# A change to a kernel

A Trainium2 kernel in raw Bass. Each change is traced through the code before it is run; then its result is given, and at the end why.

## The inputs

From the reference program:

~~~python
D_MODEL = 1024
BATCH = 1
SEQ = 256
DEPTH = 2
N_HEADS = 16
HEAD_DIM = D_MODEL // N_HEADS
CONV_WIDTH = 31
D_FF = ((8 * D_MODEL // 3) + 127) // 128 * 128
N_EXPERTS = 8
TOP_K = 2
Q_BLOCK = 128
EPS = 1e-6
N_A_LAYERS = (DEPTH + 1) // 2
N_B_LAYERS = DEPTH - N_A_LAYERS
N_DENSE = (DEPTH + 1) // 2
N_MOE = DEPTH // 2
FORGET_BIAS_MEAN = 2.0
DEPTH_2 = 1
HEAD_DIM_2 = 64
MIX_WIDTH = D_MODEL
ATT_HEADS = 8
GDN_HEADS = 8
ATT_WIDTH = ATT_HEADS * HEAD_DIM_2
GDN_WIDTH = GDN_HEADS * HEAD_DIM_2
MOBA_BLOCK = 256
MOBA_TOPK = 3
MOBA_QCHUNK = 32
GDN_CHUNK = 64
CONV_WIDTH_2 = 4
D_FF_2 = 4 * D_MODEL
REL_BUCKETS = 32
REL_MAX_EXACT = 16
REL_MAX_DIST = 128
IN_SIZES = [ATT_WIDTH, ATT_WIDTH, ATT_WIDTH, 3 * GDN_WIDTH, GDN_WIDTH, GDN_HEADS, GDN_HEADS]
IN_COLS = sum(IN_SIZES)
_drawn_inputs = setup_inputs
def setup_inputs(seed=0):
    out = dict(first_inputs(seed))
    for name, value in second_inputs(seed + 1).items():
        if name != "x":
            out[name + "_2"] = value
    return out
def setup_inputs(seed=0):
    import zlib
    import numpy as np
    out = dict(_drawn_inputs(seed))
    spreads = {}
    factors = {}
    for name, (base, spread) in spreads.items():
        noise = np.random.default_rng([zlib.crc32(name.encode()), seed]).standard_normal(out[name].shape)
        drawn = base * np.exp(spread * noise) if base else spread * noise
        out[name] = __import__('jax').numpy.asarray(drawn.astype(out[name].dtype))
    for name, factor in factors.items():
        out[name] = (out[name] * factor).astype(out[name].dtype)
    return out
~~~

## The kernel

This version passes the check below. Parts that the changes do not touch are left out, as marked.

~~~python
from contextlib import ExitStack
import numpy as np
import concourse.bass as bass
from concourse import mybir
F32 = mybir.dt.float32
I32 = mybir.dt.int32
F32R = mybir.dt.float32r
ALU = mybir.AluOpType
ACT = mybir.ActivationFunctionType
AX = mybir.AxisListType.X
P = 128
D = 1024
SEQ = 256
TT = SEQ // P
DC = D // P
# ... lines 16 to 22 left out
EXPERTS = 8
# ... lines 24 to 35 left out
UNIT = 4096
N_WIN, N_WOUT, N_FFN, N_Q, N_KV, N_O = 4, 2, 17, 2, 4, 2
NATIVE = N_WIN + N_WOUT
# ... lines 39 to 41 left out
SPLIT = 3
HALF = UNIT // 2
HALVES = 33
PAIRED = 30
# ... lines 46 to 48 left out
POST0 = N_PRE + EXPERTS * PER_EXPERT
CONST_NAMES = ["ident", "anti", "causal", "blockdecay", "before", "ones", "iota", "tri64", "all64"]
CONST = {n: i * P for i, n in enumerate(CONST_NAMES)}
# ... lines 52 to 59 stand in the diff
                  ("w_dw", TAPS * DC), ("b_dw", DC), ("ln_g", DC), ("ln_b", DC), ("pre_mix", DC),
                  ("pre_mlp", DC), ("conv2", TAPS2 * 12), ("b_f", 1), ("relb", GH)]:
# ... lines 62 to 67 left out
def shape_constants():
# ... lines 69 to 92 left out
    large = exact + (np.log(np.maximum(d, 1).astype(np.float32) / np.float32(exact))
                     / np.float32(np.log(128 / exact)) * np.float32(exact)).astype(np.int32)
    bucket = np.where(d < exact, d, np.minimum(large, BUCKETS - 1))
    bias = np.zeros((BUCKETS, 2 * HK), np.float32)
# ... lines 97 to 102 stand in the diff
        self.full, self.free, self.uses, self.at, self.next = full, free, [0] * 8, {}, 0
    def add(self, name):
        b = self.next
        self.at[name] = (b, self.uses[b])
# ... lines 107 to 109 left out
        self.at[name] = (b, self.uses[b])
# ... lines 111 to 118 left out
def build(nc, dr, out, dbg=None):
    with ExitStack() as ctx:
        def sb(name, cols, dt=F32):
            return ctx.enter_context(nc.sbuf_tensor(name, [P, cols], dt))
        sems = {}
        def S(name):
            if name not in sems:
                sems[name] = ctx.enter_context(nc.semaphore(name))
            return sems[name]
# ... lines 128 to 135 left out
        wl = sb("wl", SPLIT * HALF, F32R)
        x_t = sb("x_t", TT * D)
        h_t, h_r = sb2("h_t", TT * D)
        ht_t, ht_r = sb2("ht_t", DC * SEQ)
        big, big_r = sb2("big", 8192)
        f1, f1_r = sb2("f1", 2048)
        f2, f2_r = sb2("f2", 2048)
        f3, f3_r = sb2("f3", 2048)
        g1 = sb("g1", 2048)
        gb = sb("gb", 2 * D)
        cst = sb("cst", N_CONST)
        vec = sb("vec", N_VEC)
        nar = sb("nar", N_NARROW)
        row = sb("row", N_ROW)
        ss = sb("ss", 16)
# ... lines 151 to 157 stand in the diff
        HT = ht_t[:, :].rearrange("p (c s) -> p c s", c=DC)
        OTS = [ht_t[:, :].rearrange("p (t d) -> p t d", t=TT), f3[:, 0:1024].rearrange("p (t d) -> p t d", t=TT)]
        def C(name, n=P):
            return cst[:, CONST[name]:CONST[name] + n]
# ... lines 162 to 198 left out
        for tt in range(TT):
# ... lines 200 to 218 left out
        for tt in range(TT):
# ... lines 220 to 227 left out
        for tt in range(TT):
            for j in range(3):
                post.add(("tm", tt, j))
        for tt in range(TT):
            post.add(("v2", tt))
        plan_attention(post, 1, GH)
        for tt in range(TT):
# ... lines 235 to 237 left out
        for tt in range(TT):
# ... lines 239 to 241 left out
        for n, tt in (("C0", 0), ("QK", 0), ("QK", 1), ("C0", 1)):
# ... lines 243 to 253 left out
        for tt in range(TT):
# ... lines 255 to 260 left out
        for tt in range(TT):
# ... lines 262 to 270 left out
        for tt in range(TT):
# ... lines 272 to 275 left out
        for tt in range(TT):
# ... lines 277 to 293 left out
        class Chain:
# ... lines 295 to 300 left out
            def go(self, ins):
                self.n += 1
                ins.then_inc(self.sem, 1)
# ... lines 304 to 334 left out
        SUMS = rt[:, 96:128].rearrange("p (t h) -> p t h", t=TT)
        FA = big[:, 5888:5888 + 4 * SEQ].rearrange("p (b s) -> p b s", b=4)
        KT = f1[:, :].rearrange("p (c s) -> p c s", s=SEQ)
        HKBS = [t[:, 1024:2048].rearrange("p (h s) -> p h s", s=SEQ) for t in (f1, f3)]
# ... lines 339 to 345 stand in the diff
        ATEL = f2_r[:, 1024:2048].rearrange("p (b n) -> p b n", b=2)
# ... lines 347 to 352 stand in the diff
        CP = big[:, 6920:6924]
        POSI = rt[:, 0:24].rearrange("p (t i) -> p t i", t=TT)
        GATI = rt[:, 24:48].rearrange("p (t i) -> p t i", t=TT)
# ... lines 356 to 413 left out
        def _(sp):
            sp.dma_start(X, dr["x"].rearrange("(t p) d -> p t d", p=P)).then_inc(S("ld_x"), 16)
            sp.dma_start(cst[:, :], dr["const"]).then_inc(S("ld_const"), 16)
            sp.dma_start(vec[:, :], dr["vec"]).then_inc(S("ld_vec"), 16)
            sp.dma_start(nar[:, :], dr["narrow"]).then_inc(S("ld_narrow"), 16)
            sp.dma_start(row[:, :], dr["rows"].partition_broadcast(P)).then_inc(S("ld_row"), 16)
            sp.dma_start(gb[:, 0:D], dr["gains"][0, :].partition_broadcast(P)).then_inc(S("ld_gb0"), 16)
            sp.dma_start(gb[:, D:2 * D], dr["gains"][1, :].partition_broadcast(P)).then_inc(S("ld_gb1"), 16)
            sp.dma_start(g1[0:BUCKETS, 0:2 * HK], dr["bias"]).then_inc(S("ld_bias"), 16)
            ws = dr["ws"]
            for n in range(N_PRE):
                if n == NATIVE:
                    sp.wait_ge(S("gb0_used"), 2)
                    sp.dma_start(gb[:, 0:D], dr["gains"][4, :].partition_broadcast(P)).then_inc(S("ld_gb0"), 16)
                k = (n - N_PRE) % RAW
                if n >= RAW + NATIVE:
                    sp.wait_ge(S("p_split"), pre_last_half(n - RAW) + 1)
                elif n >= RAW:
                    sp.wait_ge(S("used"), n - RAW + 1)
                cols = HALF if n == NATIVE + N_FFN - 1 else UNIT
                dst = slot(k) if n < NATIVE else raw[:, k * UNIT:(k + 1) * UNIT]
                sp.dma_start(dst[:, 0:cols], ws[n, :, 0:cols]).then_inc(S(f"ld_w{k}"), 16)
            def expert_units(i, e):
                for j in range(LOADS):
                    k = j % RAW
                    gone = 2 * (j - RAW) + 2 + RAW if j >= RAW else j + 1
                    sp.wait_ge(S("split"), i * HALVES + gone)
                    h = 2 * j if j < PAIRED // 2 else j + PAIRED // 2
                    at, cols = h % 2 * HALF, UNIT if h < PAIRED else HALF
# ... lines 443 to 448 stand in the diff
            n_items = sp.value_load(nit[0:1, 0:1], min_val=EXPERTS, max_val=EXPERTS + 3)
            with sp.If(n_items > EXPERTS):
                with sp.Fori(EXPERTS, n_items) as i:
                    e = sp.value_load(nit[0:1, bass.ds(i - (EXPERTS - 1), 1)], min_val=0, max_val=EXPERTS - 1)
                    expert_units(i, e)
            sp.wait_ge(S("h_ready"), 8)
            sp.dma_start(gb[:, 0:D], dr["gains"][2, :].partition_broadcast(P)).then_inc(S("ld_gb0"), 16)
            for n in range(N_POST):
                k = n % RAW
                if n < RAW:
                    sp.wait_ge(S("split"), n_items * HALVES + n + 1)
                else:
                    sp.wait_ge(S("b_split"), 2 * (n - RAW) + 2)
                ins = sp.dma_start(raw[:, k * UNIT:(k + 1) * UNIT], ws[POST0 + n, :, :])
                ins.then_inc(S(f"ld_b{k}" if n else "ld_e0"), 16)
                if n == RAW:
                    sp.wait_ge(S("gb1_used"), 1)
                    sp.dma_start(gb[:, D:2 * D], dr["gains"][3, :].partition_broadcast(P)).then_inc(S("ld_gb1"), 16)
            for tt in range(TT):
                sp.wait_ge(S("y_ready"), tt + 1)
                sp.dma_start(out[tt * P:(tt + 1) * P, :], X[:, tt, :]).then_inc(S("stored"), 16)
            sp.wait_ge(S("stored"), 16 * TT)
        @block.gpsimd
        def _(pool):
            nc.gpsimd.memset(U[:, :, 0:TAPS - 1], 0.0).then_inc(S("pad"), 1)
            pool.wait_ge(S("ld_gb0"), 16)
            pool.wait_ge(S("h_ready"), 2)
            for tt in range(TT):
                nc.gpsimd.tensor_tensor(X[:, tt, :], X[:, tt, :], gb[:, 0:D], ALU.add).then_inc(S("gb0_used"), 1)
            pool.wait_ge(S("x_ffn"), 2)
            nc.gpsimd.memset(big[:, 0:HEADS * SEQ], 0.0).then_inc(S("pad"), 1)
# ... lines 480 to 485 stand in the diff
            nc.gpsimd.memset(g1[:, :], 0.0).then_inc(S("pad"), 1)
            pool.dma_start(dr["scratch"], f1[0:GH, 0:HK]).then_inc(S("hk_out"), 16)
# ... lines 488 to 493 left out
        def norm_act(act, B, u, ready, order, gains):
            for tt in range(TT):
# ... lines 496 to 501 left out
                nc.scalar.activation(ss[:, 4 + tt:5 + tt], ss[:, tt:tt + 1], ACT.Sqrt,
                                     bias=cst[:, EPSCOL:EPSCOL + 1]).then_inc(S("root"), 1)
            if u in split_base:
                for j in range(4):
                    bank = filled(act, B, ("T", u, j))
                    for gname, pair in gains:
                        for c in range(2 * j, 2 * j + 2):
                            src = bank[:, (c % 2) * SEQ:(c % 2 + 1) * SEQ].rearrange("p (t s) -> p t s", t=TT)
                            nc.scalar.activation(pair.hi[:, c], src, ACT.Copy, scale=V(gname, c)).then_inc(S("ht_hi"), 1)
            elif gains:
                transposed(act, B, u, gains, 0)
        def transposed(eng, B, u, gains, half):
            for j in range(half, 4, 2):
                bank = filled(eng, B, ("T", u, j))
                for gname, dst in gains:
                    for c in range(2 * j, 2 * j + 2):
# ... lines 518 to 524 left out
                        ins.then_inc(S("ht_act" if half == 0 else "ht_dve"), 1)
                eng.wait_ge(S("ht_act" if half == 0 else "ht_dve"), ht_count[u] * 4 + (j // 2 + 1) * 2)
                eng.sem_inc(B.free[B.at[("T", u, j)][0]], 1)
        ht_count = {0: 0, 3: 1}
        split_base = {1: 0, 2: DC, 5: 3 * DC, 7: 4 * DC}
        def lows_dve(dve, B, u, gains):
            n = split_base[u]
            for j in range(4):
# ... lines 533 to 535 left out
                for gname, pair in gains:
                    for c in range(2 * j, 2 * j + 2):
                        src = bank[:, (c % 2) * SEQ:(c % 2 + 1) * SEQ].rearrange("p (t s) -> p t s", t=TT)
                        nc.vector.scalar_tensor_tensor(pair.lo[:, c], src, V(gname, c), pair.hi[:, c].bitcast(F32),
                                                       ALU.mult, ALU.subtract).then_inc(S("ht_lo"), 1)
            dve.wait_ge(S("ht_lo"), n)
            for j in range(4):
                dve.sem_inc(B.free[B.at[("T", u, j)][0]], 1)
# ... lines 544 to 560 left out
        def pay(ins):
            if owed:
                ins.then_inc(S(owed.pop()), 1)
            return ins
# ... lines 565 to 572 left out
                        ins = nc.tensor.transpose(bank[:, o:o + P], H[:, tt, c * P:(c + 1) * P], C("ident"))
# ... lines 574 to 580 left out
        def add_four(dve, B, name, done, final):
            for tt in range(TT):
                for c in range(2):
                    bank = filled(dve, B, (name, tt, c))
                    dst = X[:, tt, c * 512:(c + 1) * 512]
# ... lines 586 to 599 left out
        def high_pre(act):
            h = count("high_pre")
            n, part = pre_unit(h)
# ... lines 603 to 607 left out
        def low_pre(dve):
            h = count("low_pre")
            n, part = pre_unit(h)
# ... lines 611 to 613 left out
        def high_post(act):
            h = count("high_post")
            n, part = h // 2, h % 2
# ... lines 617 to 622 left out
        def low_post(dve):
            h = count("low_post")
            n, part = h // 2, h % 2
# ... lines 626 to 654 left out
        def mlp_act(act):
            for s in range(FT2 // 2):
# ... lines 657 to 662 left out
                nc.scalar.activation(two(ATH[:, s % 2]), PRF[:, s % 2, :], ACT.Copy).then_inc(S("m_ath"), 1)
                if s and todo["high_post"] < 2 * N_POST:
                    high_post(act)
        def mlp_dve(dve):
            for s in range(FT2 // 2):
# ... lines 668 to 673 left out
                nc.vector.tensor_tensor(two(ATL[:, s % 2]), PRF[:, s % 2, :], two(ATH[:, s % 2]).bitcast(F32),
                                        ALU.subtract).then_inc(S("m_at"), 1)
                if s and todo["low_post"] < 2 * N_POST:
                    low_post(dve)
        def attention_act(act, B, a, heads, base):
            PR, PT = PRS[a], PTS[a]
            def heads_out(n):
                bank = filled(act, B, ("OT", n))
                nc.scalar.activation(HTK.hi[:, 2 * n:2 * n + 2], bank[:, :].rearrange("p (c t s) -> p c t s", t=TT, s=P),
                                     ACT.Copy).then_inc(S("o_high"), 1)
# ... lines 684 to 710 left out
        def high_part(act, i, h):
# ... lines 712 to 717 left out
            nc.scalar.activation(half_of(wh, h % SPLIT), raw_half(h % HALVES), ACT.Copy).then_inc(S("high"), 1)
        def low_part(dve, i, h):
# ... lines 720 to 737 stand in the diff
            act.wait_ge(S("e_misc"), misc)
            nc.scalar.activation(gathered(HTGH, half), bank[:, :], ACT.Copy).then_inc(S("e_hh"), 1)
        def gather_low(dve, n, half, bank=ps[7]):
            dve.wait_ge(S("e_hh"), n)
            nc.vector.tensor_tensor(gathered(HTGL, half), bank[:, :], gathered(HTGH, half).bitcast(F32),
                                    ALU.subtract).then_inc(S("e_miscfree"), 1)
        def mix_act(act, name):
            for tt in range(TT):
# ... lines 746 to 754 left out
                nc.scalar.activation(ss[:, 4 + tt:5 + tt], ss[:, 12:13], ACT.Sqrt,
                                     bias=cst[:, EPSCOL:EPSCOL + 1]).then_inc(S(name + "_root"), 1)
        def delta_act(act, ch):
# ... lines 758 to 786 left out
            nc.scalar.activation(IDR, C("ident"), ACT.Copy).then_inc(S("nar_high"), 1)
            nc.scalar.activation(BDR, C("blockdecay"), ACT.Copy).then_inc(S("nar_high"), 1)
# ... lines 789 to 846 left out
        def _(act):
# ... lines 848 to 863 left out
            for i in CONV_PE:
# ... lines 865 to 868 left out
                act.sem_inc(S("conv_pe"), 1)
# ... lines 870 to 873 left out
            nc.scalar.activation(MUV, bank[:, 0:SEQ], ACT.Sqrt, scale=1.0 / D, bias=cst[:, EPSCOL:EPSCOL + 1]).then_inc(S("ln_root"), 1)
            act.wait_ge(S("ln_root"), 1)
            act.sem_inc(pre.free[pre.at[("var",)][0]], 1)
# ... lines 877 to 881 left out
            nc.scalar.activation(NH, nar[:, 0:WR], ACT.Copy).then_inc(S("nar_high"), 1)
# ... lines 883 to 895 left out
            nc.scalar.activation(IDA, C("ident"), ACT.Copy).then_inc(S("nar_high"), 1)
            nc.scalar.activation(CAU, C("causal"), ACT.Copy).then_inc(S("nar_high"), 1)
# ... lines 898 to 910 left out
            for tt in range(TT):
                act.wait_ge(S("h_ready"), 7 + tt)
                nc.scalar.activation(GH_[:, tt, :], H[:, tt, :], ACT.Copy).then_inc(S("tok_high"), 1)
            act.wait_ge(S("gap"), 1)
            nc.scalar.activation(rt[:, 60:62], rt[:, 58:60], ACT.Exp).then_inc(S("gap_exp"), 1)
            act.wait_ge(S("ld_e0"), 16)
            act.wait_ge(S("p_used"), todo["high_pre"])
            for h in range(2):
                nc.scalar.activation(half_of(wh, h), raw_half(h), ACT.Copy).then_inc(S("high"), 1)
            for half in range(2):
# ... lines 921 to 926 stand in the diff
                    w = 512 if s < 5 else 256
                    act.wait_ge(S("e_gu"), i * 12 + (2 * s + 1))
                    nc.scalar.activation(SG[:, s % 2, 0:w], ps[s % 2][:, 0:w], ACT.Silu).then_inc(S("e_silu"), 1)
                def tile_t(s):
                    w = 512 if s < 5 else 256
                    act.wait_ge(S("e_tr"), i * 6 + (s + 1))
                    nc.scalar.activation(ATEH[:, s % 2, 0:w], ps[6][:, 0:w], ACT.Copy).then_inc(S("e_ath"), 1)
                def high(*halves):
                    for h in halves:
# ... lines 936 to 942 stand in the diff
                silu(1)
# ... lines 944 to 947 left out
                high(15, 16, 17, 18, 19, 20)
# ... lines 949 to 957 stand in the diff
                silu(5)
# ... lines 959 to 971 stand in the diff
            delta_act(act, ch)
# ... lines 973 to 983 left out
        def attention_dve(dve, ch, B, a, heads, base, beside=None):
# ... lines 985 to 990 left out
            for h in range(heads + 3):
                if h < heads:
# ... lines 993 to 999 left out
                    dve.sem_inc(S("rowmax"), 1)
# ... lines 1001 to 1006 left out
                if h >= 6 and h % 4 == 2:
# ... lines 1008 to 1018 left out
                    dve.sem_inc(S("att_out"), 1)
# ... lines 1020 to 1023 left out
            dve.sem_inc(S("att_done"), 1)
        def route(dve, ch):
# ... lines 1026 to 1051 left out
            dve.sem_inc(S("chosen"), 1)
            nc.vector.tensor_tensor(t2(5), t2(1), t2(0), ALU.subtract).then_inc(S("gap"), 1)
# ... lines 1054 to 1062 left out
            ch(nc.vector.tensor_tensor(GT, GT, EQ, ALU.add))
            bank = filled(dve, pre, ("pos",))
# ... lines 1065 to 1071 stand in the diff
            dve.wait_ge(s, k)
            ch.go(nc.vector.tensor_copy(GATI[:, :, 0:e8], GT))
            ch(nc.vector.tensor_scalar(over, cnt, float(P), None, ALU.is_gt))
            ch(nc.vector.tensor_tensor_scan(rank, rt[:, 320:328], over, 0.0, ALU.mult, ALU.add))
# ... lines 1076 to 1087 left out
            for tt in range(TT):
                ch.go(nc.vector.tensor_reduce(POSI[:, tt, e8:e8 + extra], spread[tt], AX, ALU.add))
                ch.go(nc.vector.tensor_reduce(GATI[:, tt, e8:e8 + extra], spread[2 + tt], AX, ALU.add))
            ch(nc.vector.tensor_reduce(meta[:, 1:1 + extra], spread[4], AX, ALU.add))
# ... lines 1092 to 1108 stand in the diff
        def mix_dve(dve, ch, name, gbn, done):
            dve.wait_ge(S(f"ld_gb{gbn}"), 48 - 16 * gbn)
            for tt in range(TT):
# ... lines 1112 to 1118 left out
                for c in range(2):
                    b, k = post.at[(name, tt, c)]
                    dve.wait_ge(post.free[b], k + 1)
                    dst = X[:, tt, c * 512:(c + 1) * 512]
                    ch(nc.vector.tensor_tensor(dst, dst, M2[:, tt, c * 512:(c + 1) * 512], ALU.add))
                dve.sem_inc(S(done), 1)
        def heads(a):
            return a.rearrange("p t (h d) -> p t h d", d=DH)
        def per_head(a, tt=None):
# ... lines 1128 to 1130 left out
        def delta_dve(dve, ch):
# ... lines 1132 to 1154 left out
            dve.sem_inc(S("ab_ready"), 1)
# ... lines 1156 to 1163 left out
            dve.sem_inc(S("glog"), 1)
# ... lines 1165 to 1209 left out
        def scaled(dve, ch, h):
            if h >= 6:
                return
            tt, part = h // 3, h % 3
# ... lines 1214 to 1355 left out
        def _(dve):
# ... lines 1357 to 1362 left out
            def glu(i):
# ... lines 1364 to 1370 left out
                dve.sem_inc(S("glu"), 1)
            def taps(i, n=TAPS):
# ... lines 1373 to 1385 left out
                if n < TAPS:
# ... lines 1387 to 1391 left out
                    dve.sem_inc(S("conv"), 1)
# ... lines 1393 to 1412 left out
            dve.sem_inc(pre.free[pre.at[("mu",)][0]], 1)
            dve.wait_ge(S("ln_root"), 1)
            ch(nc.vector.reciprocal(MUV, MUV))
            for i in range(DC):
                nc.vector.tensor_tensor(CV[:, i, :], CV[:, i, :], MUV, ALU.mult).then_inc(S("ln_y"), 1)
            dve.wait_ge(S("nar_high"), 1)
            nc.vector.tensor_tensor(nl[:, :], nar[:, 0:WR], NH.bitcast(F32), ALU.subtract).then_inc(S("nar_low"), 1)
            low_pre(dve)
            low_pre(dve)
# ... lines 1422 to 1441 left out
            nc.vector.tensor_tensor(NLL[:, 0:SEQ], NL, NLH[:, 0:SEQ].bitcast(F32), ALU.subtract).then_inc(S("nl_ready"), 1)
            nc.vector.tensor_tensor(NLL[:, SEQ:3 * P], NL[:, 0:P], NLH[:, SEQ:3 * P].bitcast(F32), ALU.subtract).then_inc(S("nl_ready"), 1)
# ... lines 1444 to 1452 left out
            dve.sem_inc(S("split"), 2)
# ... lines 1454 to 1456 left out
            dve.sem_inc(S("split"), 1)
            add_four(dve, pre, "wo", "x_att", None)
            norm_dve(dve, ch, pre, 3, 3, [(None, HT)])
            for tt in range(TT):
# ... lines 1461 to 1464 left out
                nc.vector.tensor_tensor(GL_[:, tt, :], H[:, tt, :], GH_[:, tt, :].bitcast(F32), ALU.subtract).then_inc(S("tok_low"), 1)
            route(dve, ch)
            low_part(dve, 0, 0)
# ... lines 1468 to 1480 stand in the diff
                    dve.wait_ge(S("e_silu"), i * 6 + (s + 1))
                    nc.vector.tensor_tensor(PRD[:, s % 2, 0:w], ps[2 + s % 2][:, 0:w], SG[:, s % 2, 0:w],
                                            ALU.mult).then_inc(S("e_prod"), 1)
                def low(*halves):
                    for h in halves:
                        low_part(dve, i, h)
                def tile_low(s):
                    w = 512 if s < 5 else 256
# ... lines 1489 to 1521 stand in the diff
                low(28, 29, 30)
                tile_low(4)
                low(31)
                product(5)
                gather_low(dve, i * 2 + 3, 0)
                low(32)
                tile_low(5)
                low(33)
                gather_low(dve, i * 2 + 4, 1)
# ... lines 1531 to 1542 stand in the diff
            dve.wait_ge(S("ld_gb1"), 16)
            for tt in range(TT):
                root(dve, ch, tt, 4)
                nc.vector.scalar_tensor_tensor(X[:, tt, :], X[:, tt, :], ss[:, 6 + tt:7 + tt], gb[:, D:2 * D],
                                               ALU.mult, ALU.mult).then_inc(S("x_first"), 1)
            dve.wait_ge(S("x_first"), 2)
            dve.sem_inc(S("gb1_used"), 1)
# ... lines 1550 to 1554 left out
            dve.sem_inc(S("hk_ready"), 1)
# ... lines 1556 to 1565 left out
        def _(pe):
            ident = C("ident")
# ... lines 1568 to 1578 left out
            def half_unit_of(B):
                h = count("half_pre" if B is pre else "half_post")
                pe.wait_ge(S("p_split" if B is pre else "b_split"), h + 1)
# ... lines 1582 to 1604 left out
            def tokens(B, names, pair, c0, begin, end):
# ... lines 1606 to 1616 left out
            def down(B, name, s, steps):
                h, l = (t.rearrange("p (f n) -> p f n", f=2) for t in half_unit_of(B))
                for tt in range(TT):
                    for c in range(2):
                        bank = opened(pe, B, (name, tt, c)) if s == 0 else ps[B.at[(name, tt, c)][0]]
                        cols = slice(c * 512, (c + 1) * 512)
# ... lines 1623 to 1802 left out
            nc.tensor.matmul(bank[:, 0:e8], C("before"), RT[:, 0, :], start=True, stop=True)
            nc.tensor.matmul(bank[:, e8:2 * e8], C("ones"), RT[:, 0, :], start=True, stop=False)
            nc.tensor.matmul(bank[:, e8:2 * e8], C("before"), RT[:, 1, :], start=False, stop=True)
# ... lines 1806 to 1808 left out
            def gather(half, free_from, pg, bank=ps[7]):
                pe.wait_ge(S("e_pg"), pg)
                if free_from is not None:
                    pe.wait_ge(S("e_miscfree"), free_from)
                for c in range(4 * half, 4 * half + 4):
                    for n, (tt, part) in enumerate(((0, GH_), (1, GH_), (0, GL_), (1, GL_))):
                        ins = nc.tensor.matmul(bank[:, (c % 4) * P:(c % 4 + 1) * P], part[:, tt, c * P:(c + 1) * P], PG[:, tt, :],
                                               start=(n == 0), stop=(n == 3))
                        if n == 0:
                            pay(ins)
                ins.then_inc(S("e_misc"), 1)
# ... lines 1820 to 1828 left out
            pe.wait_ge(S("routed"), 1)
            n_items = pe.value_load(nit[0:1, 0:1], min_val=EXPERTS, max_val=EXPERTS + 3)
            with pe.Fori(0, n_items) as i:
# ... lines 1832 to 1837 left out
                def product(bank, n):
                    per = HALF // n
                    for part in range(DC // per):
                        h, l = (t.rearrange("p (c n) -> p c n", c=per) for t in half_unit())
                        for c in range(per):
# ... lines 1843 to 1845 left out
                            if k == 0:
                                pay(first)
                        if part < DC // per - 1:
                            ins.then_inc(S("e_used"), 1)
# ... lines 1850 to 1864 stand in the diff
                    n = 4 if s < 5 else 2
                    pe.wait_ge(S("e_prod"), i * 6 + (s + 1))
                    for t in range(n):
                        ins = nc.tensor.transpose(ps[6][:, t * P:(t + 1) * P], PRD[:, s % 2, t * P:(t + 1) * P], ident)
                        if t == 0:
                            pay(ins)
                    ins.then_inc(S("e_tr"), 1)
# ... lines 1872 to 1877 stand in the diff
                        h, l = (t.rearrange("p (f n) -> p f n", f=2) for t in half_unit())
                        for f in range(2):
                            t = 2 * part + f
                            for c in range(2):
                                cols = slice(c * 512, (c + 1) * 512)
# ... lines 1883 to 1885 left out
                                if t == 0 and c == 0:
                                    pay(first)
                        ins.then_inc(S("e_used"), 1)
# ... lines 1889 to 1922 stand in the diff
            pe.wait_ge(S("ld_bias"), 16)
            bank = opened(pe, post, ("hk",))
# ... lines 1925 to 2134 left out
def lay_out(inp):
# ... lines 2136 to 2139 left out
        at = 0
# ... lines 2141 to 2201 left out
    def cols(name, a):
# ... lines 2203 to 2226 left out
def kernel(**inputs):
    import concourse.bacc as bacc
    from concourse.bass_utils import run_bass_kernel_spmd
    arrays = lay_out({k: np.asarray(v) for k, v in inputs.items()})
# ... lines 2231 to 2236 stand in the diff
    return r.results[0]["out"].reshape(1, SEQ, D)
DEBUG = None
~~~

## The check

Each version is built for the chip and then run in the instruction-level simulator with its race detector on. The run must end, and the outputs must be finite and agree with the reference within bounds. A version can fail by a data race, a semaphore race, a deadlock, NaN or inf, wrong values, a read of memory that it has not written, or a refusal by the build. The simulator fills memory that was never written with NaN and refuses most reads of bytes that still belong to an earlier tile. The race detector takes semaphore waits and drains, with what follows from them, as order. Queue order serves between TensorE's matmuls and transposes, except in the row-tile case below; on another engine it does not order a compute instruction's write after an earlier compute instruction's read, whatever the distance. It also counts as data races, when nothing orders them, two engines on one PSUM bank and 32-partition quadrant, reads included; two matmuls from different row tiles of one tiling mode into one bank and quadrant; and two Pool instructions in which different Q7 cores both read or both write the same 16 partitions, the cores being counted from each operand's start partition. A wait on an engine's compute instruction covers its earlier compute instructions. Most reads of SBUF or PSUM bytes last written under another tensor's name are refused, padding included.

## Change 1, to the kernel above

~~~diff
--- before.py
+++ after.py
@@ -52,8 +52,9 @@
 LEVEL0 = len(CONST_NAMES) * P
 IOTA8 = LEVEL0 + LEVELS * P
 EPSCOL = IOTA8 + EXPERTS
+TOKENS = EPSCOL + 1
 HK = 384
-N_CONST = EPSCOL + 1
+N_CONST = TOKENS + TT
 VEC = {}
 N_VEC = 0
 for _name, _n in [("mix0", DC), ("ffn0", DC), ("mix1", DC), ("kv", DC), ("b_in", 2 * DC),
@@ -97,6 +98,7 @@
     bias[:, 0:HK] = (np.arange(BUCKETS)[:, None] == bucket) & (dist >= 0)
     bias[:, HK:] = np.where(dist >= 0, 0.0, NEG)
     c[:, EPSCOL] = EPS
+    c[:, TOKENS:TOKENS + TT] = np.arange(P)[:, None] + P * np.arange(TT)
     return c, bias
 class Banks:
     def __init__(self, full, free):
@@ -151,7 +153,7 @@
         mid, mid_r = sb2("mid", 512)
         nl = sb("nl", DC * (HEADS + 2 * GH), F32R)
         rt = sb("rt", 512)
-        nit = sb("nit", 8, I32)
+        nit = sb("nit", 12, I32)
         ps = [ctx.enter_context(nc.psum_tensor(f"ps{b}", [P, 512], F32)) for b in range(8)]
         X = x_t[:, :].rearrange("p (t d) -> p t d", t=TT)
         H = h_t[:, :].rearrange("p (t d) -> p t d", t=TT)
@@ -339,7 +341,13 @@
         HTGH = f1_r[:, 0:1024].rearrange("p (c s) -> p c s", s=P)
         HTGL = f1_r[:, 1024:2048].rearrange("p (c s) -> p c s", s=P)
         GH_ = f3_r[:, :].rearrange("p (t d) -> p t d", t=TT)
-        GL_ = h_r[:, :].rearrange("p (t d) -> p t d", t=TT)
+        GL_ = big_r[:, 0:2048].rearrange("p (t d) -> p t d", t=TT)
+        XG = h_t[:, 0:1024].rearrange("p (c n) -> p c n", c=DC)
+        IDX = nit[:, 4:5]
+        SLOT_OF = nit[:, 5:9]
+        YS = big[:, 7168:8192]
+        YG = [t[:, k * D:(k + 1) * D] for t in (big, f3) for k in range(2)]
+        IDG = rt[:, 400:404].rearrange("p (t k) -> p t k", t=TT)
         SG = big[:, 2048:3072].rearrange("p (b n) -> p b n", b=2)
         PRD = big[:, 3072:4096].rearrange("p (b n) -> p b n", b=2)
         ATEH = f2_r[:, 0:1024].rearrange("p (b n) -> p b n", b=2)
@@ -347,6 +355,7 @@
         YSH = big_r[:, 4096:5120]
         YSL = big_r[:, 5120:6144]
         PG = big_r[:, 6144:6400].rearrange("p (t s) -> p t s", t=TT)
+        PGF = big[:, 6144:6400].rearrange("p (t s) -> p t s", t=TT)
         PX = big[:, 6400:6656].rearrange("p (t s) -> p t s", t=TT)
         PTX = big_r[:, 6656:6912]
         GS = big[:, 6912:6913]
@@ -443,6 +452,9 @@
                     sp.dma_start(raw[:, k * UNIT:k * UNIT + cols],
                                  ws[bass.ds(e * PER_EXPERT + (N_PRE + h // 2), 1), :, at:at + cols].rearrange("a p n -> (a p) n"),
                                  ).then_inc(S(f"ld_e{k}"), 16)
+                    if j == 4:
+                        sp.wait_ge(S("e_ysh"), i * 2 + 2)
+                        sp.dma_start(dr["items"][bass.ds(i, 1), :, :].rearrange("a p n -> (a p) n"), YS).then_inc(S("y_out"), 16)
             with sp.Fori(0, EXPERTS) as i:
                 expert_units(i, i)
             sp.wait_ge(S("routed"), 1)
@@ -480,6 +492,29 @@
             pool.wait_ge(S("att_done"), 1)
             nc.gpsimd.memset(PTX.bitcast(F32), 0.0).then_inc(S("pad"), 1)
             nc.gpsimd.memset(GS, 0.0).then_inc(S("pad"), 1)
+            for tt in range(TT):
+                pool.wait_ge(S("h_ready"), 7 + tt)
+                pool.dma_start(dr["tokens"][tt * P:(tt + 1) * P, :], H[:, tt, :]).then_inc(S("rows_out"), 16)
+            pool.wait_ge(S("rows_out"), 16 * TT)
+            pool.wait_ge(S("routed"), 1)
+            n_items = pool.value_load(nit[0:1, 0:1], min_val=EXPERTS, max_val=EXPERTS + 3)
+            with pool.Fori(0, n_items) as i:
+                pool.wait_ge(S("e_idx"), i + 1)
+                pool.sem_inc(S("e_turn"), 1)
+                pool.indirect_dma_start(h_t[:, 0:D], None, dr["tokens"][:, :],
+                                        bass.IndirectOffsetOnAxis(ap=IDX, axis=0)).then_inc(S("e_rows"), 16)
+            pool.wait_ge(S("y_out"), n_items * 16 + 1)
+            pool.sem_inc(S("e_turn"), 1)
+            pool.wait_ge(S("slots"), 1)
+            for n in range(2 * TT):
+                pool.indirect_dma_start(YG[n], None, dr["items"].rearrange("a p n -> (a p) n"),
+                                        bass.IndirectOffsetOnAxis(ap=SLOT_OF[:, n:n + 1], axis=0)).then_inc(S("y_in"), 16)
+            pool.wait_ge(S("y_in"), 16 * 2 * TT)
+            for k in range(2):
+                for tt in range(TT):
+                    if k:
+                        pool.wait_ge(S("x_most"), tt + 1)
+                    nc.gpsimd.tensor_tensor(X[:, tt, :], X[:, tt, :], YG[2 * tt + k], ALU.add).then_inc(S("x_most"), 1)
             pool.wait_ge(S("experts_done"), 2)
             nc.gpsimd.memset(GU_[:, :, 0:TAPS2 - 1], 0.0).then_inc(S("pad"), 1)
             pool.wait_ge(S("hk_ready"), 1)
@@ -720,18 +755,18 @@
             dve.wait_ge(S("high"), i * HALVES + (h + 1))
             nc.vector.tensor_tensor(half_of(wl, h % SPLIT), raw_half(h % HALVES), half_of(wh, h % SPLIT).bitcast(F32),
                                     ALU.subtract).then_inc(S("split"), 1)
-        def item_output(act, i):
+        def item_output(act, i, dst, done):
             act.wait_ge(S("e_used"), i * HALVES + SPLIT)
-            act.wait_ge(S("e_miscfree"), i * 7 + 2)
+            act.wait_ge(S("e_miscfree"), i * 4 + 2)
             for c in range(2):
-                nc.scalar.activation(YSH[:, c * 512:(c + 1) * 512], ps[4 + c][:, :], ACT.Copy,
-                                     scale=GS).then_inc(S("e_ysh"), 1)
-        def output_low(dve, i):
+                nc.scalar.activation(dst[:, c * 512:(c + 1) * 512], ps[4 + c][:, :], ACT.Copy,
+                                     scale=GS).then_inc(S(done), 1)
+        def output_low(dve):
             for c in range(2):
-                dve.wait_ge(S("e_ysh"), i * 2 + (c + 1))
+                dve.wait_ge(S("last_high"), c + 1)
                 cols = slice(c * 512, (c + 1) * 512)
                 nc.vector.scalar_tensor_tensor(YSL[:, cols], ps[4 + c][:, :], GS, YSH[:, cols].bitcast(F32),
-                                               ALU.mult, ALU.subtract).then_inc(S("e_ys"), 1)
+                                               ALU.mult, ALU.subtract).then_inc(S("last_low"), 1)
         def gathered(t, half):
             return t[:, 4 * half:4 * half + 4, :].rearrange("p c s -> p (c s)")
         def gather_act(act, misc, half, bank=ps[7]):
@@ -921,6 +956,7 @@
                 gather_act(act, half + 1, half, ps[6 + half])
             act.wait_ge(S("routed"), 1)
             act.wait_ge(S("pad"), 4)
+            act.sem_inc(S("y_out"), 1)
             n_items = act.value_load(nit[0:1, 0:1], min_val=EXPERTS, max_val=EXPERTS + 3)
             with act.Fori(0, n_items) as i:
                 def silu(s):
@@ -936,7 +972,8 @@
                         high_part(act, i, h)
                 nc.scalar.activation(mid[0:1, 508:509], cst[0:1, 0:1], ACT.Silu).then_inc(S("e_table"), 1)
                 high(2)
-                item_output(act, i)
+                act.wait_ge(S("y_out"), i * 16 + 1)
+                item_output(act, i, YS, "e_ysh")
                 high(3, 4)
                 silu(0)
                 high(5, 6, 7, 8)
@@ -949,9 +986,6 @@
                 silu(3)
                 tile_t(2)
                 high(21, 22, 23, 24, 25, 26)
-                act.wait_ge(S("e_misc"), i * 7 + (2 + 5))
-                nc.scalar.activation(PTX, ps[7][:, 0:SEQ], ACT.Copy).then_inc(S("e_ptx"), 1)
-                nc.scalar.activation(GS, ps[7][:, SEQ:SEQ + 1], ACT.Copy).then_inc(S("e_miscfree"), 1)
                 silu(4)
                 tile_t(3)
                 high(27, 28, 29, 30)
@@ -959,13 +993,15 @@
                 tile_t(4)
                 high(31)
                 high(32)
-                gather_act(act, i * 7 + (2 + 6), 0)
+                gather_act(act, i * 4 + (2 + 3), 0)
                 tile_t(5)
                 high(33)
-                gather_act(act, i * 7 + (2 + 7), 1)
+                gather_act(act, i * 4 + (2 + 4), 1)
                 high(34)
             act.sem_inc(S("b_high"), 2)
-            item_output(act, n_items)
+            item_output(act, n_items, YSH, "last_high")
+            act.wait_ge(S("last_px"), 1)
+            nc.scalar.activation(PTX, ps[7][:, 0:SEQ], ACT.Copy).then_inc(S("last_ptx"), 1)
             norm_act(act, post, 4, "experts_done", 4, None)
             high_post(act)
             norm_act(act, post, 5, "x_first", 5, [("pre_mix", HT1)])
@@ -1065,7 +1101,7 @@
             ch(nc.vector.scalar_tensor_tensor(PV, bank[:, 0:16].rearrange("p (t e) -> p t e", t=TT), 1.0, RT,
                                               ALU.add, ALU.mult))
             ch(nc.vector.tensor_scalar(POSI[:, :, 0:e8], PV, -1.0, None, ALU.add))
-            select(dve, PG, 0, 0, "e_pg", None)
+            select(dve, PG, None, "e_pg", None)
             cnt, over, rank = (rt[:, 288 + 8 * k:296 + 8 * k] for k in range(3))
             ins = nc.vector.tensor_copy(cnt, bank[:, 16:24])
             s, k = let_go(pre, ("pos",), ins)
@@ -1092,17 +1128,31 @@
             ch.go(nc.vector.tensor_scalar(POSI[:, :, e8:e8 + extra], POSI[:, :, e8:e8 + extra], -(1.0 + P), None, ALU.add))
             ch(nc.vector.tensor_copy(nit[:, 0:4], meta))
             dve.sem_inc(S("routed"), 1)
-        def select(dve, dst, i, ahead, done, gate_of):
-            if gate_of is None:
+        def slots_of_tokens(dve, ch):
+            n = EXPERTS + 4
+            AT, IN = (rt[:, 128 + 24 * k:152 + 24 * k].rearrange("p (t i) -> p t i", t=TT) for k in range(2))
+            LAST, TWO = rt[:, 176:176 + n], rt[:, 192:196].rearrange("p (t k) -> p t k", t=TT)
+            BOTH = rt[:, 196:198]
+            item = C("iota")[:, 0:n].unsqueeze(1).to_broadcast([P, TT, n])
+            ch.go(nc.vector.tensor_copy(IDG[:, :, 0], cst[:, TOKENS:TOKENS + TT]))
+            ch.go(nc.vector.scalar_tensor_tensor(AT, item, float(P), POSI, ALU.mult, ALU.add))
+            ch.go(nc.vector.tensor_scalar(LAST, C("iota")[:, 1:1 + n], rt[:, 328:329], None, ALU.is_lt))
+            ch(nc.vector.tensor_scalar(IN, POSI, 0.0, None, ALU.is_ge))
+            ch(nc.vector.scalar_tensor_tensor(IN, POSI, float(P), IN, ALU.is_lt, ALU.mult))
+            ch(nc.vector.tensor_tensor(IN, IN, LAST.unsqueeze(1).to_broadcast([P, TT, n]), ALU.mult))
+            ch(nc.vector.scalar_tensor_tensor(AT, AT, float(P), IN, ALU.add, ALU.mult))
+            ch.go(nc.vector.tensor_reduce(TWO[:, :, 0], AT, AX, ALU.max))
+            ch(nc.vector.tensor_reduce(BOTH, AT, AX, ALU.add))
+            ch(nc.vector.tensor_tensor(TWO[:, :, 1], BOTH, TWO[:, :, 0], ALU.subtract))
+            ch(nc.vector.tensor_copy(SLOT_OF, rt[:, 192:196]))
+            dve.sem_inc(S("slots"), 1)
+        def select(dve, dst, at, done, copied):
+            if at is None:
                 cols = POSI[:, :, 0]
             else:
-                base = gate_of[1]
-                at = i + ahead
-                nc.vector.tensor_copy(CP[:, base:base + 2].unsqueeze(2), POSI[:, :, bass.ds(at, 1)]).then_inc(S("e_cp"), 1)
-                if ahead == 0:
-                    nc.vector.tensor_copy(rt[:, 400:402].unsqueeze(2), GATI[:, :, bass.ds(at, 1)]).then_inc(S("e_cp"), 1)
-                dve.wait_ge(S("e_cp"), i * 3 + (1 if ahead else 3))
-                cols = CP[:, base:base + 2]
+                nc.vector.tensor_copy(CP[:, 0:2].unsqueeze(2), POSI[:, :, bass.ds(at, 1)]).then_inc(S("e_cp"), 1)
+                dve.wait_ge(S("e_cp"), copied)
+                cols = CP[:, 0:2]
             for tt in range(TT):
                 nc.vector.tensor_scalar(dst[:, tt, :], C("iota"), cols[:, tt:tt + 1], None,
                                         ALU.is_equal).then_inc(S(done), 1)
@@ -1468,13 +1518,9 @@
             for half in range(2):
                 gather_low(dve, half + 1, half, ps[6 + half])
             low_part(dve, 0, 1)
+            slots_of_tokens(dve, ch)
             n_items = dve.value_load(nit[0:1, 0:1], min_val=EXPERTS, max_val=EXPERTS + 3)
             with dve.Fori(0, n_items) as i:
-                def scatter(r):
-                    tt, c = r // 2, r % 2
-                    dve.wait_ge(S("e_misc"), i * 7 + (2 + r + 1))
-                    dst = X[:, tt, c * 512:(c + 1) * 512]
-                    nc.vector.tensor_tensor(dst, dst, ps[7][:, :], ALU.add).then_inc(S("e_miscfree"), 1)
                 def product(s):
                     w = 512 if s < 5 else 256
                     dve.wait_ge(S("e_gu"), i * 12 + (2 * s + 2))
@@ -1489,33 +1535,32 @@
                     dve.wait_ge(S("e_ath"), i * 6 + (s + 1))
                     nc.vector.tensor_tensor(ATEL[:, s % 2, 0:w], ps[6][:, 0:w], ATEH[:, s % 2, 0:w].bitcast(F32),
                                             ALU.subtract).then_inc(S("e_at"), 1)
-                low(2)
-                output_low(dve, i)
-                select(dve, PG, i, 1, "e_pg", (i, 0))
-                low(3, 4, 5)
+                nc.vector.tensor_copy(IDG[:, :, 1:2], GATI[:, :, bass.ds(i, 1)]).then_inc(S("e_gate"), 1)
+                low(2, 3, 4, 5)
                 product(0)
                 low(6)
-                scatter(0)
-                select(dve, PX, i, 0, "e_px", (i, 2))
+                dve.wait_ge(S("e_misc"), i * 4 + (2 + 1))
+                dve.wait_ge(S("e_ysh"), i * 2 + 2)
+                nc.vector.tensor_copy(GS, ps[7][:, 0:1]).then_inc(S("e_miscfree"), 1)
+                select(dve, PG, i + 1, "e_pg", i + 1)
                 low(7, 8)
                 tile_low(0)
                 low(9)
                 product(1)
                 low(10)
-                scatter(1)
+                dve.wait_ge(S("e_misc"), i * 4 + (2 + 2))
+                nc.vector.tensor_copy(IDX, ps[7][:, 1:2]).then_inc(S("e_idx"), 1)
+                dve.wait_ge(S("e_idx"), i + 1)
+                dve.sem_inc(S("e_miscfree"), 1)
                 low(11, 12, 13, 14)
                 tile_low(1)
                 low(15)
                 product(2)
-                low(16)
-                scatter(2)
-                low(17, 18, 19, 20)
+                low(16, 17, 18, 19, 20)
                 tile_low(2)
                 low(21)
                 product(3)
-                low(22)
-                scatter(3)
-                low(23, 24, 25, 26)
+                low(22, 23, 24, 25, 26)
                 tile_low(3)
                 low(27)
                 product(4)
@@ -1531,12 +1576,14 @@
                 low(34)
             dve.wait_ge(S("split"), n_items * HALVES + (RAW + 2))
             dve.sem_inc(S("b_split"), 2)
-            output_low(dve, n_items)
+            select(dve, PX, n_items - 1, "last_sel", n_items + 1)
+            output_low(dve)
+            dve.wait_ge(S("x_most"), 2 * TT)
             for r in range(4):
                 tt, c = r // 2, r % 2
                 dve.wait_ge(S("last_full"), r + 1)
                 dst = X[:, tt, c * 512:(c + 1) * 512]
-                nc.vector.tensor_tensor(dst, dst, ps[4 + r][:, :], ALU.add).then_inc(S("last_added"), 1)
+                nc.vector.tensor_tensor(dst, dst, ps[r][:, :], ALU.add).then_inc(S("last_added"), 1)
                 if c:
                     dve.wait_ge(S("last_added"), r + 1)
                     dve.sem_inc(S("experts_done"), 1)
@@ -1850,15 +1897,22 @@
                     ins.then_inc(S("e_gu"), 1)
                     owed.append("e_used")
                 def misc(r):
-                    pe.wait_ge(S("e_miscfree"), i * 7 + (2 + r))
-                def scatter(n):
-                    misc(n)
-                    if n == 0:
-                        pe.wait_ge(S("e_ys"), i * 2 + 2)
-                    for part in (YSH, YSL):
-                        ins = nc.tensor.matmul(ps[7][:, :], PTX[:, (n // 2) * P:(n // 2 + 1) * P],
-                                               part[:, (n % 2) * 512:(n % 2 + 1) * 512], start=part is YSH, stop=part is YSL)
-                        if part is YSH:
+                    pe.wait_ge(S("e_miscfree"), i * 4 + (2 + r))
+                def one_hot(r, pg, k):
+                    misc(r)
+                    pe.wait_ge(S("e_pg"), pg)
+                    for tt in range(TT):
+                        ins = nc.tensor.matmul(ps[7][:, k:k + 1], PGF[:, tt, :], IDG[:, tt, 1 - k:2 - k],
+                                               start=(tt == 0), stop=(tt == TT - 1))
+                        if tt == 0:
+                            pay(ins)
+                    ins.then_inc(S("e_misc"), 1)
+                def rows(half):
+                    misc(2 + half)
+                    pe.wait_ge(S("e_rows"), (i + 1) * 16)
+                    for c in range(4):
+                        ins = nc.tensor.transpose(ps[7][:, c * P:(c + 1) * P], XG[:, 4 * half + c, :], ident)
+                        if c == 0:
                             pay(ins)
                     ins.then_inc(S("e_misc"), 1)
                 def transposes(s):
@@ -1872,6 +1926,8 @@
                 def down_step(s, between=None):
                     n = 4 if s < 5 else 2
                     pe.wait_ge(S("e_at"), i * 6 + (s + 1))
+                    if s == 0:
+                        pe.wait_ge(S("e_ysh"), i * 2 + 2)
                     for part in range(n // 2):
                         if part and between:
                             between()
@@ -1889,34 +1945,33 @@
                 misc(0)
                 for s in range(6):
                     product(ps[s % 2], 512 if s < 5 else 256)
-                    if s == 4:
-                        misc(4)
-                        pe.wait_ge(S("e_px"), i * 2 + 2)
-                        for tt in range(TT):
-                            pay(nc.tensor.transpose(ps[7][:, tt * P:(tt + 1) * P], PX[:, tt, :], ident))
-                        for tt in range(TT):
-                            ins = nc.tensor.matmul(ps[7][:, SEQ:SEQ + 1], PX[:, tt, :], rt[:, 400 + tt:401 + tt],
-                                                   start=(tt == 0), stop=(tt == TT - 1))
-                        ins.then_inc(S("e_misc"), 1)
+                    if s == 0:
+                        pe.wait_ge(S("e_gate"), i + 1)
+                        one_hot(0, i * 2 + 2, 0)
+                    if s == 1:
+                        one_hot(1, i * 2 + 4, 1)
                     if s:
                         transposes(s - 1)
                     product(ps[2 + s % 2], 512 if s < 5 else 256)
-                    if s < 4:
-                        scatter(s)
                     if s == 5:
-                        gather(0, i * 7 + (2 + 5), i * 2 + 4)
+                        rows(0)
                         def between():
                             transposes(5)
-                            gather(1, i * 7 + (2 + 6), i * 2 + 4)
+                            rows(1)
                         down_step(4, between)
                     elif s:
                         down_step(s - 1)
                 down_step(5)
-            pe.wait_ge(S("e_ys"), n_items * 2 + 2)
-            pe.wait_ge(S("e_miscfree"), n_items * 7 + 2)
+            pe.wait_ge(S("e_miscfree"), n_items * 4 + 2)
+            pe.wait_ge(S("last_sel"), 2)
+            for tt in range(TT):
+                ins = nc.tensor.transpose(ps[7][:, tt * P:(tt + 1) * P], PX[:, tt, :], ident)
+            ins.then_inc(S("last_px"), 1)
+            pe.wait_ge(S("last_ptx"), 1)
             for n in range(4):
+                pe.wait_ge(S("last_low"), n % 2 + 1)
                 for part in (YSH, YSL):
-                    ins = nc.tensor.matmul(ps[4 + n][:, :], PTX[:, (n // 2) * P:(n // 2 + 1) * P], part[:, (n % 2) * 512:(n % 2 + 1) * 512],
+                    ins = nc.tensor.matmul(ps[n][:, :], PTX[:, (n // 2) * P:(n // 2 + 1) * P], part[:, (n % 2) * 512:(n % 2 + 1) * 512],
                                            start=part is YSH, stop=part is YSL)
                 ins.then_inc(S("last_full"), 1)
             pe.wait_ge(S("experts_done"), 2)
@@ -2231,6 +2286,8 @@
     nc = bacc.Bacc("TRN2", target_bir_lowering=False, num_devices=1)
     dr = {k: nc.dram_tensor("in_" + k, a.shape, F32, kind="ExternalInput").ap() for k, a in arrays.items()}
     dr["scratch"] = nc.dram_tensor("scratch", (GH, HK), F32).ap()
+    dr["tokens"] = nc.dram_tensor("tokens", (SEQ, D), F32).ap()
+    dr["items"] = nc.dram_tensor("items", (EXPERTS + 4, P, D), F32).ap()
     out = nc.dram_tensor("out", (SEQ, D), F32, kind="ExternalOutput").ap()
     build(nc, dr, out, DEBUG(nc) if DEBUG else None)
     r = run_bass_kernel_spmd(nc, [{"in_" + k: a for k, a in arrays.items()}], core_ids=[0])
~~~

### Trace

1. The hunks in order.
 - Constants: TOKENS, two columns of token ids.
 - `nit` grows from 8 to 12 columns.
 - GL_ moves to big 0:2048. XG (h_t 0:1024), IDX (nit 4), SLOT_OF (nit 5:9), YS (big 7168:8192), YG (big 0:2048 and f3), IDG (rt 400:404) and PGF are added.
 - SP: a store of YS to `items[i]` at j == 4.
 - Pool: stores H to `tokens`, gathers rows per item, gathers outputs at the end, adds into X.
 - item_output is split into a loop form and a last form; output_low keeps only the last form.
 - ACT: `y_out` waits; the PTX and GS copies leave the loop.
 - select is simplified; slots_of_tokens is new.
 - DVE: the scatters go; GS and IDX copies come.
 - PE: one_hot and rows replace the scatter, the PX step and the in-loop gather; the final matmuls use ps[0..3].
 - Two DRAM tensors are added.

2. Does the `e_misc`/`e_miscfree` count close at four per item? Before the loop two gathers give 2 and 2. In item i PE raises e_misc to 4i+3 (one_hot 0), 4i+4 (one_hot 1), 4i+5 and 4i+6 (rows). DVE waits 4i+3 and 4i+4; ACT waits `i * 4 + (2 + 3)` and `(2 + 4)`. e_miscfree gets GS (4i+3), the sem_inc after IDX (4i+4), and two gather_low (4i+5, 4i+6). `misc(r)` waits 4i+2+r, so every ps[7] reuse follows its reader. For i=0, one_hot(0) waits 2 and rows(1) waits 5; for i=7 they wait 30 and 33. It closes, and the final `n_items * 4 + 2` equals the end value.

3. Are the item indices right? PG holds item i on entry. one_hot(0, 2i+2, 0) multiplies PG by IDG column 1, the gate of item i set under `e_gate`. DVE waits e_misc 4i+3 before `select(dve, PG, i + 1, ...)`, so PG is not overwritten while read. one_hot(1, 2i+4, 1) multiplies item i+1's PG by token ids. Sums of one nonzero term up to 255 are exact, and the copy to I32 gives the row. An empty slot gives row 0 with gate 0. CP is copied once per item, so `copied` is i+1, and n_items+1 for the last select. The CP rewrite is ordered after the previous select's reads, because PE waited e_pg 2i+4 before the e_misc that DVE then waits for.

4. GS: item_output in item i scales item i-1's result by the gate written in item i-1. DVE rewrites GS only after `e_ysh` i*2+2, so after both ACT reads. ACT sees the earlier GS through `e_miscfree` 4i+2. For i=0 GS is the Pool's zero, covered by pad 4, and YS becomes 0 as before. Closed.

5. IDX and XG: Pool waits `e_idx` i+1 and gathers into h_t 0:1024. The old H readers include the `tokens` stores (`rows_out` 32 is waited) and the DVE subtract to GL_, earlier in DVE order. ACT's read of H precedes that subtract. The previous item's transposes precede PE's one_hot(1), on which e_idx depends. IDX is rewritten only after PE passed `e_rows` for the previous gather. rows() waits `(i + 1) * 16`. The transposed layout is [d, slot], the one `gathered` expects; fp32 data with an fp32 identity is legal.

6. Does the store of YS deadlock? SP stops at j == 4 for e_ysh 2i+2. By then halves 0 to 9 of item i are loaded. ACT needs high(2), `y_out` 16i+1, and e_used and `e_miscfree` of the previous item, none of which needs loads 5 onward. For i=0 ACT's own sem_inc supplies the 1; for i=1 store 0 supplies 17. Store i is issued only after ACT's wait 16i+1, so no other increment can meet that wait. The Trainium skill's DMA page asks for a semaphore at 0 at first DMA use and waits at multiples of 16; here it starts at 1. Every wait is one above a full count, so the last of the sixteen increments is still required. What remains is a possible refusal, which no printed line shows.

7. Owed `e_used`: one_hot pays on tt == 0, and rows pays on its first transpose. After the second product of s=0 the next product pays at k == 0, as the first product of s=0 already did with the second. One unpaid unit among three split buffers does not stop the next. one_hot(1) needs DVE past low(6), GS and select; DVE gets there after product(0), which needs only s=0. tile_low(0) comes later than the select. No cycle appears.

8. Banks without the scatters: down_step(0) waits e_ysh 2i+2 before refilling ps[4] and ps[5], and no DVE read of them is left in the loop. ps[0..1] and ps[2..3] are rewritten two steps later, after transposes waited `e_prod`. ps[6] is rewritten only after down_step waited `e_at`. Closed.

9. Slots: `items[0]` is the zero store, so item i's output lies at rows (i+1)*128 onward. AT = (128*item + pos + 128) * IN agrees, and unused entries point to row 0. LAST keeps item+1 < n_items if rt 328 holds the count; it stands just past the scan's 320:328, and its write is left out. Max, and sum minus max, give the two rows. IN and AT read all 12 POSI columns, while the extras appear to fill three. Is column 11 written? The writers are left out. For finite contents LAST is zero there (12 < n_items fails), so for IN and AT stale finite numbers are harmless; only never-written bytes would hurt them. SUMS at rt 96:128 shows that rt is already attention scratch.

10. The end: Pool waits all stores with `n_items * 16 + 1` and then `slots`. It overwrites GL_ and GH_, whose only PE readers are the gathers before the loop. `y_in` 64 is the full count of four gathers. The Pool adds are chained by `x_most`, and DVE waits for 4 before its own X adds. Stores reach items 0 to n_items-1, so the last item goes by PX, PTX, YSH and YSL. PE transposes PX after `last_sel` 2, ACT copies it, and PE waits `last_ptx` and `last_low`. ps[0..3] have no readers by then; DVE's ps[r] read waits `last_full` r+1 while PE is in another bank. output_low reads ps[4+c] after ACT has read it. experts_done still guards the post phase.

11. The moved GL_ and new YS depend on big 0:2048 and 7168:8192 being idle. PG read as PGF depends on `sb2` giving one storage under both names. Those lines are left out. SG, PRD, YSH, YSL, PG, PX, PTX, GS and CP do not overlap them. SG to CP end at 6924, below 7168. The Pool memset of big 0:4096 comes before attention, whose end precedes the GL_ write.

12. No certain fault was found. The riskiest new access is the indirect gather into h_t over H, closed by `pool.wait_ge(S("rows_out"), 16 * TT)` and `e_idx`. The residual doubts are the semaphore that starts at 1, POSI's last column and unseen users of big. The forecast is a pass.

Verdict before the run: it passes the check (chance of passing: 73 in 100).

### Result

The version read memory that it had not written, or went out of bounds.

~~~text
RuntimeError: Attempt to read data for sbuf tensor big (id: 15) accessed memory that's potentially conflicting with
  - big_r (line 124, 
~~~

## Trying a fix

The message, cut after "line 124, ", refuses a read through `big` of bytes tied to `big_r`. `PG` is `big_r` 6144:6400, and every `select(dve, PG, ...)` writes it under that name. The change adds `PGF`, the same columns through `big`, and `one_hot` reads it as the stationary operand after `e_pg`. So the first read, in item 0, finds bytes last written under the other name. Step 11 asked only for shared storage, which is not enough: the names must agree. The repair must read through `big_r` yet keep F32, since `IDG` is F32 and gates need full precision. A bitcast view does both, as `GH_[:, tt, :].bitcast(F32)` does already. `XG`, `YS`, `YG`, `PX` and `GL_` are each read under the name that writes them.

~~~diff
--- before.py
+++ after.py
@@ -356,5 +356,5 @@
         YSL = big_r[:, 5120:6144]
         PG = big_r[:, 6144:6400].rearrange("p (t s) -> p t s", t=TT)
-        PGF = big[:, 6144:6400].rearrange("p (t s) -> p t s", t=TT)
+        PGF = big_r[:, 6144:6400].bitcast(F32).rearrange("p (t s) -> p t s", t=TT)
         PX = big[:, 6400:6656].rearrange("p (t s) -> p t s", t=TT)
         PTX = big_r[:, 6656:6912]
~~~

`PGF` now names the tensor that `select` writes, so the refused read is gone; address, dtype, waits and counts stay as they were. The bitcast form is already used on `big_r` by `PTX.bitcast(F32)`. The run stopped early in the item loop, so later parts are untested: `y_out` starting at 1, the indirect gathers and left-out users of `big`. These keep the chance moderate. Chance of passing: 62 in 100.

The patched version passed the check.

The pass confirms the naming cause. The patch only quiets the check: the matmul reads the same bytes, as F32, after the same waits, and nothing of the change is given up. "The run stopped early in the item loop" is inferred; the message gives no place. `act.sem_inc(S("y_out"), 1)` before that semaphore's first DMA passed too and remains a place to mend; the patched version was not run on a chip.

## Why change 1 failed

The rule is the check's own: "Most reads of SBUF or PSUM bytes last written under another tensor's name are refused, padding included". Before the change the in-loop `gather` was protected because it read `PG[:, tt, :]` under the writer's name. A chip should not be harmed: the message shows that the bytes of `big` and `big_r` overlap, and the `e_pg` wait already orders write before read. That both names begin at the same address rests on `sb2`, whose lines are left out. Only the checker objects.

The trace in hindsight. Step 11 went wrong. It reached the pair and treated shared storage as the thing to be proved, although the rule goes by name. Step 3 had the same gap: it followed the order and arithmetic of `PG` without asking under which name the matmul reads. Step 12 then left `PGF` out of its residual doubts.

Both names were printed, and `output_low` shows how a second dtype is taken without a second name: `YSH[:, cols].bitcast(F32)`.

The pass answers the doubt about the last column of `POSI`, since a read of memory that the version has not written would have failed the check. It does not settle `y_out` for a chip: the Trainium skill's DMA page asks for 0 at a semaphore's first DMA use.

To carry over. When a change reads bytes that can be reached under more than one tensor name, compare the name of the read with the name of the last write, padding included; `.bitcast` on the writer's tensor is one way to take a second dtype under this check, as the patched version does.
